# A change to a kernel

A Trainium2 kernel in Tile for eight cores. Each change is traced through the code before it is run; then its result is given, and at the end why.

## The inputs

From the reference program:

~~~python
D_MODEL = 1024
BATCH = 1
SEQ = 1024
DEPTH = 1
CHUNK = 64
WINDOW = 128
WIN_CHUNKS = WINDOW // CHUNK
KEY_BLOCK = WIN_CHUNKS * CHUNK
HEAD_DIM = 64
ATTN_WIDTH = D_MODEL // 2
N_Q_HEADS = ATTN_WIDTH // HEAD_DIM
N_KV_HEADS = 2
Q_PER_KV = N_Q_HEADS // N_KV_HEADS
KV_WIDTH = N_KV_HEADS * HEAD_DIM
POOL_WIDTH = D_MODEL - ATTN_WIDTH
POOL_WINDOWS = (2, 4, 8, 16)
N_POOL_GROUPS = len(POOL_WINDOWS)
POOL_GROUP_DIM = POOL_WIDTH // N_POOL_GROUPS
IN_WIDTH = ATTN_WIDTH + 2 * KV_WIDTH + POOL_WIDTH
MIX_WIDTH = ATTN_WIDTH + POOL_WIDTH
D_FF = -(-8 * D_MODEL // (3 * 256)) * 256
N_BUCKETS = 32
MAX_DISTANCE = 128
EPS = 1e-6
NEG_INF = -1e30
N_MOD = 6
kernel_name = "hybrid_swa_sink_pool_block"
_drawn_inputs = setup_float32
def setup_float32(seed: int = 0) -> dict:
    key = jax.random.key(0)
    ks = jax.random.split(key, 20)
    f32 = jnp.float32
    nrm = lambda k, shape, s: jax.random.normal(k, shape, f32) * s
    return {
        "x": nrm(ks[0], (BATCH, SEQ, D_MODEL), 1.0),
        "c": nrm(ks[1], (BATCH, D_MODEL), 1.0),
        "w_ada": nrm(ks[2], (DEPTH, D_MODEL, N_MOD * D_MODEL), 0.5 * D_MODEL ** -0.5),
        "b_ada": nrm(ks[3], (DEPTH, N_MOD * D_MODEL), 0.1),
        "norm1_gain": 1.0 + nrm(ks[4], (DEPTH, D_MODEL), 0.05),
        "w_in": nrm(ks[5], (DEPTH, D_MODEL, IN_WIDTH), D_MODEL ** -0.5),
        "q_gain": 1.0 + nrm(ks[6], (DEPTH, HEAD_DIM), 0.05),
        "k_gain": 1.0 + nrm(ks[7], (DEPTH, HEAD_DIM), 0.05),
        "attn_sinks": nrm(ks[8], (DEPTH, N_Q_HEADS), 0.5),
        "rel_bias_table": nrm(ks[9], (N_BUCKETS, N_Q_HEADS), 0.5),
        "w_pool": nrm(ks[10], (DEPTH, N_POOL_GROUPS, POOL_GROUP_DIM, POOL_GROUP_DIM), POOL_GROUP_DIM ** -0.5),
        "pool_scale": 1.0 + nrm(ks[11], (DEPTH, POOL_WIDTH), 0.1),
        "attn_out_gain": 1.0 + nrm(ks[12], (DEPTH, ATTN_WIDTH), 0.05),
        "pool_out_gain": 1.0 + nrm(ks[13], (DEPTH, POOL_WIDTH), 0.05),
        "w_out": nrm(ks[14], (DEPTH, MIX_WIDTH, D_MODEL), MIX_WIDTH ** -0.5),
        "norm2_gain": 1.0 + nrm(ks[15], (DEPTH, D_MODEL), 0.05),
        "w_gate": nrm(ks[16], (DEPTH, D_MODEL, D_FF), D_MODEL ** -0.5),
        "w_up": nrm(ks[17], (DEPTH, D_MODEL, D_FF), D_MODEL ** -0.5),
        "w_down": nrm(ks[18], (DEPTH, D_FF, D_MODEL), D_FF ** -0.5),
    }
def setup_float32(seed=0):
    import zlib
    import numpy as np
    out = dict(_drawn_inputs(seed))
    spreads = {}
    factors = {'norm1_gain': 4.099,
     'q_gain': 8.0,
     'k_gain': 8.0,
     'attn_sinks': 8.0,
     'attn_out_gain': 5.202,
     'pool_out_gain': 5.202,
     'norm2_gain': 4.005}
    for name, (base, spread) in spreads.items():
        noise = np.random.default_rng([zlib.crc32(name.encode()), seed]).standard_normal(out[name].shape)
        drawn = base * np.exp(spread * noise) if base else spread * noise
        out[name] = __import__('jax').numpy.asarray(drawn.astype(out[name].dtype))
    for name, factor in factors.items():
        out[name] = (out[name] * factor).astype(out[name].dtype)
    return out
def setup_inputs():
    return {k: jnp.asarray(v).astype(jnp.bfloat16) for k, v in setup_float32(0).items()}
~~~

## The kernel

This version passes the check below. Parts that the changes do not touch are left out, as marked.

~~~python
import ml_dtypes
import numpy as np
from concourse import bass, mybir
from concourse.libnrt import (
    PhysicalAddress,
    get_dma_mask_from_physical,
    logical_to_physical_core_id,
)
BF = mybir.dt.bfloat16
F32 = mybir.dt.float32
FH = mybir.dt.float16
ALU = mybir.AluOpType
ACT = mybir.ActivationFunctionType
AX = mybir.AxisListType
EPS = 1e-6
NEG = -1e30
POOL_W = (2, 4, 8, 16)
REL_RUNS = [
    (15, 37), (14, 27), (13, 18), (12, 14), (11, 9), (10, 7), (9, 4), (8, 4),
    (7, 1), (6, 1), (5, 1), (4, 1), (3, 1), (2, 1), (1, 1), (0, 1),
    (17, 1), (18, 1), (19, 1), (20, 1), (21, 1), (22, 1), (23, 1),
    (24, 4), (25, 4), (26, 7), (27, 9), (28, 14), (29, 18),
]
NQ = 4
def input_shard_spec():
    return {
        "w_gate": (None, None, "hbm"),
        "w_up": (None, None, "hbm"),
        "w_down": (None, "hbm", None),
    }
def peer(arm, rank):
    base = arm.logical % 128
    base -= base % 8
    phys = logical_to_physical_core_id(base + rank, arm.node_id_4, trn_type="TRN2")
    pa = PhysicalAddress.from_phys(phys)
    mask = get_dma_mask_from_physical(arm.pa.phys, phys)
    return pa, mask
def allgather_rows(cc, arm, dst, row, sem, pieces):
    mine = arm.logical % 8
    mask, dests = 0xFFFF, []
    for r in range(8):
        if r == mine:
            dests.append(arm.pa)
        else:
            pa, m = peer(arm, r)
            mask &= m
            dests.append(pa)
    moves = []
    for a in range(pieces):
        p = pieces * mine + a
        o = dst[p : p + 1, :]
        moves.append((
            [row[0:1, 128 * a : 128 * a + 128]],
            [bass.Dst(o, rid=d.rid, pnc=d.pnc, write_sem=sem.sem) for d in dests],
        ))
    cc.remote_dma_fused([bass.RemoteDMATransfer(dma_engine_mask=mask, pieces=moves)])
    cc.wait_inc(sem, 8 * mask.bit_count(), acquire=[dst])
def onehot_table():
    oh = np.zeros((32, 191), np.float32)
    r = 0
# ... lines 61 to 69 left out
    return t.astype(ml_dtypes.bfloat16)
def band_table():
    t = np.zeros((2, 144, 512), np.float32)
    for first in range(2):
# ... lines 74 to 83 left out
def kernel(tc, ins, outs):
# ... lines 85 to 91 left out
    V, S, G, T = nc.vector, nc.scalar, nc.gpsimd, nc.tensor
    ET = mybir.EngineType
    Pool = ET.Pool
    SYNC = mybir.DependencyInfo(mybir.DependencyClass.Sync, mybir.DependencyReason.DATA)
    def after(dma, inst):
        tc.add_manual_dep(dma.ins, inst.ins.name, SYNC, reason="load behind an exchange")
# ... lines 98 to 102 left out
    ):
        def tl(shape, dt, name):
            return sb.tile(shape, dt, name=name)
        def bank(name, dt=F32):
            return psp.tile([128, 512 if dt == F32 else 1024], dt, tag="bank", name=name)
        modr1 = tl([16, 128], FH, "modr1")
        modr2 = tl([32, 128], FH, "modr2")
# ... lines 110 to 114 left out
        wa1 = sb.tile([128, 8, 256], BF, name="wa1", tag="wa1")
        wa2 = tl([128, 8, 512], BF, "wa2")
        ba1 = tl([1, 256], BF, "ba1")
        ba2 = tl([1, 512], BF, "ba2")
        xm = tl([128, 1024], BF, "xm")
        xh = tl([64, 1024], BF, "xh")
        vn1 = tl([8, 128], BF, "vn1")
        vqk = tl([2, 128], BF, "vqk")
        vr = tl([16, 128], BF, "vr")
        psb = tl([128, 512], BF, "psb")
        wqk = sb.tile([128, 8, 640], BF, name="wqk", tag="wa")
        wvp = sb.tile([128, 8, 640], BF, name="wvp", tag="wb")
        wpool = tl([128, 4, 128], BF, "wpool")
        wout = tl([128, 8, 1024], BF, "wout")
        wg = tl([128, 8, 1408], BF, "wg")
        wu = tl([128, 8, 1408], BF, "wu")
# ... lines 131 to 136 left out
        junk = tl([128, 1024], BF, "junk")
# ... lines 138 to 140 left out
        w_g = ins["w_gate"][0].rearrange("(t p) n -> p t n", p=128)
        w_u = ins["w_up"][0].rearrange("(t p) n -> p t n", p=128)
        w_d = ins["w_down"][0].rearrange("(t p) n -> p t n", p=128)
        ld = lambda o, i: nc.sync.dma_start(out=o, in_=i)
        ident = tl([128, 128], BF, "ident")
        G.memset(ident[:], 1.0)
        G.affine_select(
            out=ident[:], in_=ident[:], compare_op=ALU.is_equal, fill=0.0, base=0,
            pattern=[[-1, 128]], channel_multiplier=1,
        )
        S.preload_act_table_set("natural_log_exp_and_others")
        ld(crow[:], ins["c"][0].rearrange("(k p) -> k p", p=128))
        S.dma_start(out=wqk[:, 0:2, :], in_=w_in[:, 0:2, 0:640])
        S.dma_start(out=rtab[:], in_=rt_d[:, :])
        S.dma_start(out=tab4[:], in_=ins["rel_bias_table"][:, :].unsqueeze(0).to_broadcast([4, 32, 8]))
        pid = nc.sync.partition_id()
        ld(xh[:], x[bass.ds(nc.sync.snap((pid * 128 + 960) % 1024), 64), :])
        for q in range(2):
            ld(wa1[:, 4 * q : 4 * q + 4, :], w_ada[:, 4 * q : 4 * q + 4, bass.ds(pid * 256, 256)])
        ld(xm[:], x[bass.ds(pid * 128, 128), :])
        ld(ba1[:], ins["b_ada"][0:1, bass.ds(pid * 256, 256)])
        ld(negf[:], fl_d[bass.ds(pid, 1), :].to_broadcast([128, 1]))
        G.dma_start(out=vn1[:], in_=vec("norm1_gain"))
        for i, nm in enumerate(("q_gain", "k_gain")):
            G.dma_start(
                out=vqk[i : i + 1, :].rearrange("o (a d) -> o a d", a=2),
                in_=ins[nm][0:1, :].unsqueeze(1).to_broadcast([1, 2, 64]),
            )
        G.dma_start(out=sinkb[:], in_=ins["attn_sinks"][0:1, :].to_broadcast([128, 8]))
        for q in (1, 2):
            ld(wqk[:, 2 * q : 2 * q + 2, :], w_in[:, 2 * q : 2 * q + 2, 0:640])
        ones = tl([128, 128], BF, "ones")
        V.memset(ones[:], 1.0)
        fill = tl([128, 512], BF, "fill")
        V.memset(fill[:], 0.0)
# ... lines 176 to 186 left out
        V.tensor_copy(idf[:], ident[:])
        def rsqrt_mean(dst, src, n):
            S.activation(dst, src, ACT.Ln, bias=epsb[0 : dst.shape[0], :], scale=1.0 / n)
            S.activation(dst, dst, ACT.Exp, scale=-0.5)
# ... lines 191 to 194 left out
        ) as cc:
            s_m1, s_m2, s_h2, s_r2, s_p0, s_p1, *s_g = cc.sems
            warm = bank("warm")
            def spin(n):
                for _ in range(n):
                    T.matmul(warm[:], ones[:], fill[:], start=True, stop=True)
# ... lines 201 to 206 left out
            V.reciprocal(ce[:], ce[:])
            cT = tl([128, 8], FH, "cT")
            V.tensor_tensor(cT[:], ce[:], pc[:, 0:8], ALU.mult)
            spin(4)
            bd = tl([128, 4, 8], BF, "bd")
            V.tensor_tensor(
                bd[:], tab4[:].unsqueeze(1).to_broadcast([128, 4, 8]),
                rtab[:, 192:196].unsqueeze(2).to_broadcast([128, 4, 8]), ALU.mult,
            )
            biasM = tl([128, 4, 128], BF, "biasM")
            biasF = tl([128, 4, 128], BF, "biasF")
            pb = bank("pb")
            def bias_half(g):
                for kk in range(32):
                    T.matmul(
                        pb[64 * g : 64 * g + 64, 16 * kk : 16 * kk + 16], rtab[:, 127 - 4 * kk : 191 - 4 * kk],
                        bd[:, :, 4 * g : 4 * g + 4], start=True, stop=True,
                    )
            bias_half(0)
            wq = tl([128, 8, 4, 2, 64], BF, "wq")
            def wq_copy(k, act=False):
                src = wqk[:, k, 0:512].rearrange("p (g j d) -> p j g d", g=2, j=4)
                if act:
                    S.copy(wq[:, k], src)
                else:
                    V.tensor_copy(wq[:, k], src)
            wq_copy(0, True)
            wq_copy(1, True)
            rs1 = tl([128, 2], F32, "rs1")
            rs1h = tl([64, 1], F32, "rs1h")
            dg1 = tl([128, 128], FH, "dg1")
            dg1h = tl([64, 64], FH, "dg1h")
            junkh = tl([64, 1024], BF, "junkh")
            V.tensor_tensor_reduce(
                junkh[:], xh[:], xh[:], scale=1.0, scalar=0.0, op0=ALU.mult, op1=ALU.add, accum_out=rs1h[:]
            )
            rsqrt_mean(rs1h[:], rs1h[:], 1024)
            V.tensor_scalar(dg1h[:], idh[0:64, 0:64], rs1h[:], None, ALU.mult)
            pm1 = bank("pm1")
            for k in range(8):
                T.matmul(pm1[0:1, 0:256], cT[:, k : k + 1], wa1[:, k, :], start=k == 0, stop=k == 7)
            mrow1 = tl([1, 256], FH, "mrow1")
            pxh = bank("pxh")
            for k in range(8):
                T.matmul(
                    pxh[:, 64 * k : 64 * k + 64], xh[:, 128 * k : 128 * k + 128], dg1h[:], start=True, stop=True
                )
            m1 = V.tensor_tensor(mrow1[:], pm1[0:1, 0:256], ba1[:], ALU.add)
            for arm in tc.SwitchCoreId([Pool], n=512):
                allgather_rows(cc, arm, modr1[:], mrow1[:], s_m1, 2)
            after(ld(wqk[:, 6:8, :], w_in[:, 6:8, 0:640]), m1)
            for q in range(2):
                ld(wvp[:, 4 * q : 4 * q + 4, :], w_in[:, 4 * q : 4 * q + 4, 640:1280])
            ld(ba2[:], ins["b_ada"][0:1, bass.ds(pid * 512 + 2048, 512)])
            ld(wa2[:], w_ada[:, :, bass.ds(pid * 512 + 2048, 512)])
            boff = nc.sync.snap((pid + 7) // 8)
            ld(band[:], bt_d[bass.ds(boff, 1), 0:128, :].rearrange("o s n -> (o s) n"))
            ld(bandh[:], bt_d[bass.ds(boff, 1), 128:144, :].rearrange("o s n -> (o s) n"))
            ld(wpool[:], ins["w_pool"][0].rearrange("g c d -> c g d"))
            ld(psb[:], ins["pool_scale"][0:1, :].to_broadcast([128, 512]))
            for r0, n, nm in ((0, 8, "norm2_gain"), (8, 4, "attn_out_gain"), (12, 4, "pool_out_gain")):
                ld(vr[r0 : r0 + n, :], vec(nm))
            ld(wout[:, 0:4, :], w_out[:, 0:4, :])
            S.activation(junk[:, 0:512], xm[:, 0:512], ACT.Square, accum_out=rs1[:, 0:1])
            V.tensor_tensor_reduce(
                junk[:, 512:1024], xm[:, 512:1024], xm[:, 512:1024], scale=1.0, scalar=0.0, op0=ALU.mult,
                op1=ALU.add, accum_out=rs1[:, 1:2],
            )
            V.tensor_tensor(rs1[:, 0:1], rs1[:, 0:1], rs1[:, 1:2], ALU.add)
            rsqrt_mean(rs1[:, 0:1], rs1[:, 0:1], 1024)
            xs = tl([128, 8, 192], FH, "xs")
            V.tensor_copy(xs[:, :, 0:64], pxh[:].rearrange("p (k r) -> p k r", k=8))
            V.tensor_scalar(dg1[:], idh[:], rs1[:, 0:1], None, ALU.mult)
            bias_half(1)
            pxr = bank("pxr", BF)
            for k in range(8):
                T.transpose(pxr[:, 128 * k : 128 * k + 128], xm[:, 128 * k : 128 * k + 128], ident[:])
            xT = tl([128, 8, 128], BF, "xT")
            pxo = [bank("pxo0"), bank("pxo1")]
            for k in range(8):
                T.matmul(
                    pxo[k // 4][:, 128 * (k % 4) : 128 * (k % 4) + 128], xm[:, 128 * k : 128 * k + 128], dg1[:],
                    start=True, stop=True,
                )
            pxo3 = [b[:].rearrange("p (k r) -> p k r", k=4) for b in pxo]
            pv = bank("pv", BF)
            T.transpose(pv[:, 0:8], vn1[:], ident[0:8, 0:8])
            T.transpose(pv[:, 8:10], vqk[:], ident[0:2, 0:2])
            vc = tl([128, 10], F32, "vc")
            S.copy(xs[:, 0:4, 64:192], pxo3[0])
            V.tensor_copy(xs[:, 4:8, 64:192], pxo3[1])
            V.tensor_copy(vc[:], pv[:, 0:10])
            qkg = tl([128, 1], F32, "qkg")
            V.scalar_tensor_tensor(qkg[:], vc[:, 8:9], 0.125, vc[:, 9:10], ALU.mult, ALU.mult)
            pmt = bank("pmt", FH)
            T.transpose(pmt[:, 0:16], modr1[:], idh[0:16, 0:16])
            spin(3)
            a1 = tl([128, 8], F32, "a1")
            b1 = tl([128, 8], F32, "b1")
            V.scalar_tensor_tensor(a1[:], pmt[:, 8:16], 1.0, vc[:, 0:8], ALU.add, ALU.mult)
            V.tensor_copy(b1[:], pmt[:, 0:8])
            hT = [tl([128, 5, 192], FH, "hT0"), tl([128, 3, 192], FH, "hT1")]
            hsl = {0: (0, 0), 1: (1, 0), 2: (0, 1), 3: (0, 2), 4: (1, 1), 5: (0, 3), 6: (0, 4), 7: (1, 2)}
            for k in range(8):
                i, o = hsl[k]
                if i == 0:
                    V.tensor_scalar(
                        hT[0][:, o, :], xs[:, k, :], a1[:, k : k + 1], b1[:, k : k + 1], ALU.mult, ALU.add
                    )
                else:
                    S.activation(
                        hT[1][:, o, :], xs[:, k, :], ACT.Identity, bias=b1[:, k : k + 1], scale=a1[:, k : k + 1]
                    )
            def h_(k, lo, hi):
                return hT[hsl[k][0]][:, hsl[k][1], lo:hi]
            for k in range(2, 8):
                wq_copy(k, k in (3, 5))
            V.tensor_copy(biasM[:], pb[:].rearrange("q (k h) -> q h k", h=4))
            V.tensor_copy(biasF[:, :, 64:128], biasM[:, :, 64:128])
            V.tensor_scalar(biasF[:, :, 0:64], biasM[:, :, 0:64], negf[:], None, ALU.add)
            nsink = tl([128, 8], F32, "nsink")
            V.tensor_scalar(nsink[:], sinkb[:], -1.0, None, ALU.mult)
            pS = [bank("pS0"), bank("pS1")]
            def bias_mm(g):
                gs = slice(64 * g, 64 * g + 64)
                for c in range(2):
                    bt = biasF if c == 0 else biasM
                    T.matmul(
                        pS[g][64 * c : 64 * c + 64, :], ident[gs, gs], bt[gs].rearrange("q h k -> q (h k)"),
                        start=True, stop=False,
                    )
            pqk = [bank("pqk0"), bank("pqk1")]
            sqs, psq, rrs = {}, {}, {}
            rrt = sb.tile([128, 1024], F32, name="rrt", tag="x1")
            def qtile(j):
                o = pqk[j // 2][:, (192 if j < 2 else 0) + 128 * (j % 2) :][:, 0:128]
                for k in range(8):
                    T.matmul(o, wq[:, k, j].rearrange("p g d -> p (g d)"), h_(k, 64, 192), start=k == 0, stop=k == 7)
            def square(u, n):
                sqs[u] = rot.tile([128, 512], BF, name="sq", tag="ra")
                S.activation(sqs[u][:, 0:n], pqk[u][:, 0:n], ACT.Square)
            def headsum(u, n):
                psq[u] = bank("pss")
                T.matmul(psq[u][:, 0:n], blk[:], sqs[u][:, 0:n], start=True, stop=True)
            def headrs(u, n):
                rrs[u] = rrt[:, 512 * u : 512 * u + 512]
                rsqrt_mean(rrs[u][:, 0:n], psq[u][:, 0:n], 64)
            for k in range(8):
                T.matmul(pqk[0][:, 0:192], wqk[:, k, 512:640], h_(k, 0, 192), start=k == 0, stop=k == 7)
            qtile(0)
            qtile(1)
            square(0, 448)
            qtile(2)
            qtile(3)
            square(1, 256)
            bias_mm(0)
            headsum(0, 448)
            headrs(0, 448)
            bias_mm(1)
            headsum(1, 256)
            headrs(1, 256)
            S.copy(xT[:].rearrange("p k r -> p (k r)"), pxr[:])
            ppo, pph = bank("ppo"), bank("pph")
            for k in range(8):
                T.matmul(ppo[:], h_(k, 64, 192), wvp[:, k, 128:640], start=k == 0, stop=k == 7)
            def score_mm(g):
                gs = slice(64 * g, 64 * g + 64)
                for c in range(2):
                    cs = slice(64 * c, 64 * c + 64)
                    for j in range(4):
                        T.matmul(
                            pS[g][cs, 128 * j : 128 * j + 128], qT[gs, j, cs], kT[gs, 64 * c : 64 * c + 128],
                            start=False, stop=j == 3,
                        )
            qT = tl([128, 4, 128], FH, "qT")
            kT = tl([128, 192], FH, "kT")
            V.scalar_tensor_tensor(kT[:], pqk[0][:, 0:192], qkg[:], rrs[0][:, 0:192], ALU.mult, ALU.mult)
            V.tensor_tensor(qT[:, 0:2, :], pqk[0][:, 192:448], rrs[0][:, 192:448], ALU.mult)
            V.tensor_tensor(qT[:, 2:4, :], pqk[1][:, 0:256], rrs[1][:, 0:256], ALU.mult)
            prow = tl([128, 512], FH, "prow")
            prowh = tl([16, 512], FH, "prowh")
            V.tensor_copy(prow[:], ppo[:])
            score_mm(0)
            score_mm(1)
            for k in range(8):
                T.matmul(pph[0:16, :], h_(k, 48, 64), wvp[:, k, 128:640], start=k == 0, stop=k == 7)
            pvv = bank("pvv")
            for c in range(2):
                for k in range(8):
                    T.matmul(
                        pvv[:, 128 * c : 128 * c + 128], h_(k, 64 * c, 64 * c + 128), wvp[:, k, 0:128],
                        start=k == 0, stop=k == 7,
                    )
            P = tl([128, 2, 4, 128], FH, "P")
            PT = tl([128, 2, 4, 128], FH, "PT")
            an = tl([128, 8, 64], FH, "an")
            nm = tl([128, 8], F32, "nm")
            den = tl([128, 8], F32, "den")
            es = tl([128, 8], F32, "es")
            mx = tl([128, 8], F32, "mx")
            rden = tl([128, 8], F32, "rden")
            ssa = tl([128, 2], F32, "ssa")
            s1 = tl([128, 4, 128], F32, "s1")
            vt = tl([128, 2, 128], BF, "vt")
            g4s = [slice(0, 4), slice(4, 8)]
            ps3 = [pS[g][:].rearrange("p (j k) -> p j k", j=4) for g in range(2)]
            for g in range(2):
                V.tensor_reduce(mx[:, g4s[g]], ps3[g], AX.X, ALU.max)
                V.scalar_tensor_tensor(nm[:, g4s[g]], mx[:, g4s[g]], -1.0, nsink[:, g4s[g]], ALU.mult, ALU.min)
            for j in range(4):
                S.activation(P[:, 0, j, :], ps3[0][:, j, :], ACT.Exp, bias=nm[:, j : j + 1], accum_out=den[:, j : j + 1])
            V.tensor_tensor(s1[:], ps3[1], nm[:, 4:8].unsqueeze(2).to_broadcast([128, 4, 128]), ALU.add)
            S.activation(P[:, 1], s1[:], ACT.Exp)
            V.tensor_tensor(es[:], nm[:], nsink[:], ALU.subtract)
            S.activation(es[:], es[:], ACT.Exp)
            V.tensor_copy(prowh[:], pph[0:16, :])
            pts, pat = [None, None], [None, None]
            def turnP(g):
                pts[g] = bank("pt", FH)
                for j in range(4):
                    T.transpose(pts[g][:, 128 * j : 128 * j + 128], P[:, g, j, :], idh[:])
            def values(g):
                pat[g] = bank("pat%d" % g)
                for c in range(2):
                    for j in range(4):
                        T.matmul(
                            pat[g][64 * c : 64 * c + 64, 64 * j : 64 * j + 64],
                            PT[:, g, j, 64 * c : 64 * c + 64], vt[:, c, 64 * g : 64 * g + 64],
                            start=True, stop=True,
                        )
            def normed(g):
                V.tensor_tensor(rden[:, g4s[g]], den[:, g4s[g]], es[:, g4s[g]], ALU.add)
                V.reciprocal(rden[:, g4s[g]], rden[:, g4s[g]])
                V.tensor_tensor(
                    an[:, g4s[g], :], pat[g][:, 0:256].rearrange("p (j d) -> p j d", j=4),
                    rden[:, g4s[g]].unsqueeze(2).to_broadcast([128, 4, 64]), ALU.mult,
                )
                S.activation(
                    junk[:, 256 * g : 256 * g + 256], an[:, g4s[g], :].rearrange("p j d -> p (j d)"), ACT.Square,
                    accum_out=ssa[:, g : g + 1],
                )
            pm2 = bank("pm2")
            def mod2(ks):
                for k in ks:
                    T.matmul(pm2[0:1, :], cT[:, k : k + 1], wa2[:, k, :], start=k == 0, stop=k == 7)
            turnP(0)
            V.tensor_copy(PT[:, 0].rearrange("p j r -> p (j r)"), pts[0][:, 0:512])
            V.tensor_copy(vt[:].rearrange("p c d -> p (c d)"), pvv[:, 0:256])
            mod2(range(4))
            turnP(1)
            S.copy(PT[:, 1].rearrange("p j r -> p (j r)"), pts[1][:, 0:512])
            values(0)
            V.tensor_reduce(den[:, 4:8], P[:, 1], AX.X, ALU.add)
            pmx = bank("pmx")
            for g in range(4):
                gc = slice(128 * g, 128 * g + 128)
                T.matmul(pmx[:, gc], prow[:, gc], band[:, gc], start=True, stop=False)
                T.matmul(pmx[:, gc], prowh[:, gc], bandh[:, gc], start=False, stop=True)
            mixT = tl([128, 512], FH, "mixT")
            wps = tl([128, 4, 128], FH, "wps")
            G.tensor_tensor(wps[:].rearrange("p g d -> p (g d)"), wpool[:].rearrange("p g d -> p (g d)"), psb[:], ALU.mult)
            mod2(range(4, 8))
            values(1)
            normed(0)
            S.copy(mixT[:], pmx[:])
            mrow2 = tl([1, 512], FH, "mrow2")
            m2 = V.tensor_tensor(mrow2[:], pm2[0:1, :], ba2[:], ALU.add)
            for arm in tc.SwitchCoreId([Pool], n=512):
                allgather_rows(cc, arm, modr2[:], mrow2[:], s_m2, 4)
            py = bank("py")
            for g in range(4):
                gc = slice(128 * g, 128 * g + 128)
                T.matmul(py[:, gc], mixT[:, gc], wps[:, g, :], start=True, stop=True)
            normed(1)
            spin(4)
            pn = tl([128, 512], FH, "pn")
            rp = tl([128, 1], F32, "rp")
            ra = tl([128, 1], F32, "ra")
            V.tensor_tensor(ra[:], ssa[:, 0:1], ssa[:, 1:2], ALU.add)
            V.tensor_copy(pn[:], py[:])
            rsqrt_mean(ra[:], ra[:], 512)
            S.activation(junk[:, 512:1024], py[:], ACT.Square, accum_out=rp[:])
            rsqrt_mean(rp[:], rp[:], 512)
            vc2 = tl([128, 16], F32, "vc2")
            pv2 = bank("pv2", BF)
            T.transpose(pv2[:, 0:16], vr[:], ident[0:16, 0:16])
            V.tensor_copy(vc2[:], pv2[:, 0:16])
            after(ld(wout[:, 4:8, 0:512], w_out[:, 4:8, 0:512]), m2)
            ld(wout[:, 4:8, 512:1024], w_out[:, 4:8, 512:1024])
            for i in range(6):
                lo = 256 * (i // 2)
                ld((wg, wu)[i % 2][:, :, lo : lo + 256], (w_g, w_u)[i % 2][:, :, lo : lo + 256])
            mg = [tl([128, 2, 128], BF, "mg%d" % i) for i in range(4)]
            def branch_turn(src, rr, m0, gcol, name):
                dg = tl([128, 128], FH, "dg" + name)
                V.tensor_scalar(dg[:], idh[:], rr, None, ALU.mult)
                for half in range(2):
                    ptr = bank("ptr")
                    for i in range(2):
                        t = 2 * half + i
                        T.matmul(
                            ptr[:, 128 * i : 128 * i + 128], src[:, 128 * t : 128 * t + 128], dg[:],
                            start=True, stop=True,
                        )
                    dst = mg[(m0 + 2 * half) // 2]
                    for i in range(2):
                        gain = vc2[:, gcol + 2 * half + i : gcol + 2 * half + i + 1]
                        sl = ptr[:, 128 * i : 128 * i + 128]
                        if half == 0:
                            V.tensor_scalar(dst[:, i, :], sl, gain, None, ALU.mult)
                        else:
                            S.activation(dst[:, i, :], sl, ACT.Copy, scale=gain)
            branch_turn(an[:].rearrange("p h d -> p (h d)"), ra[:], 0, 8, "a")
            px = [bank("px%d" % b) for b in range(4)]
            for b in range(4):
                T.matmul(px[b][:, 0:256], ones[0:1, :], zrow[:], start=True, stop=False)
            def oproj(t, ms, last):
                for m in ms:
                    T.matmul(
                        px[t // 2][:, 128 * (t % 2) : 128 * (t % 2) + 128],
                        wout[:, m, 128 * t : 128 * t + 128], mg[m // 2][:, m % 2, :],
                        start=False, stop=last and m == ms[-1] and t % 2 == 1,
                    )
# ... lines 530 to 541 left out
            xa2 = sb.tile([128, 8, 128], F32, name="xa2", tag="wa1")
# ... lines 543 to 546 left out
            for t in range(8):
                oproj(t, (4, 5, 6, 7), True)
                if t % 2 == 1:
                    for u in (t - 1, t):
                        src = px[u // 2][:, 128 * (u % 2) : 128 * (u % 2) + 128]
                        last = V.scalar_tensor_tensor(
                            h2T[:, 0, u, 0:128], src, ga2[:, u : u + 1], xa2[:, u, :], ALU.mult, ALU.add
                        )
                    for u in (t - 1, t):
                        src = px[u // 2][:, 128 * (u % 2) : 128 * (u % 2) + 128]
                        S.activation(x1T[:, u, :], src, ACT.Copy, scale=mc2[:, u : u + 1])
                    G.tensor_tensor(x1T[:, t - 1 : t + 1, :], x1T[:, t - 1 : t + 1, :], xT[:, t - 1 : t + 1, :], ALU.add)
                    S.activation(sq2[:, t - 1 : t + 1, :], x1T[:, t - 1 : t + 1, :], ACT.Square)
            for arm in tc.SwitchCoreId([Pool], n=512):
                pa, mask = peer(arm, (arm.logical % 8) ^ 1)
                cc.remote_dma(
                    h2T[:, 1], h2T[:, 0], remote_sem=s_h2, pid=pa.pnc, routing_id=pa.rid, dma_engine_mask=mask
                )
            x1 = sb.tile([128, 1024], F32, name="x1", tag="x1")
            actT = tl([128, 11, 256], BF, "actT")
            pfs = {}
            def gate_up(f, rows):
                if f not in pfs:
                    pfs[f] = [bank("pfg"), bank("pfu")]
                fs = slice(128 * f, 128 * f + 128)
                for i, w in enumerate((wg, wu)):
                    for k in range(8):
                        if rows is None:
                            o, r = pfs[f][i][:, 0:258], h2T[:, :, k, :]
                        else:
                            o, r = pfs[f][i][:, 129 * rows : 129 * rows + 129], h2T[:, rows, k, :]
                        T.matmul(o, w[:, k, fs], r, start=k == 0, stop=k == 7)
            def act(f):
                pg3, pu3 = [p[:, 0:258].rearrange("p (s r) -> p s r", s=2) for p in pfs[f]]
                tg = rot.tile([128, 2, 128], F32, name="tg", tag="rb")
                bg = rot.tile([128, 1], F32, name="bg")
                V.tensor_copy(bg[:], pg3[:, 0, 128:129])
                V.tensor_tensor(tg[:], pg3[:, :, 0:128], r2[:], ALU.mult)
                sg = rot.tile([128, 2, 128], F32, name="sg", tag="ra")
                S.activation(sg[:], tg[:], ACT.Silu, bias=bg[:])
                tu = rot.tile([128, 2, 128], F32, name="tu", tag="rc")
# ... lines 588 to 594 left out
            for u in range(8):
                T.matmul(pn2[:, 0:128], ones[:], sq2[:, u, :], start=u == 0, stop=u == 7)
            S.activation(r2[:, 0, :], pn2[:, 0:128], ACT.Ln, bias=epsb[:], scale=1.0 / 1024)
            last = S.activation(r2[:, 0, :], r2[:, 0, :], ACT.Exp, scale=-0.5)
            for arm in tc.SwitchCoreId([Pool], n=512):
                pa, mask = peer(arm, (arm.logical % 8) ^ 1)
                cc.wait_inc(s_h2, mask.bit_count(), acquire=[h2T[:, 1]])
                cc.remote_dma(
                    r2[:, 1], r2[:, 0], remote_sem=s_r2, pid=pa.pnc, routing_id=pa.rid, dma_engine_mask=mask
                )
                cc.wait_inc(s_r2, mask.bit_count(), acquire=[r2[:, 1]])
            dg2 = tl([128, 8, 128], FH, "dg2")
            G.tensor_tensor(
                dg2[:], idh[:].unsqueeze(1).to_broadcast([128, 8, 128]),
                mc2[:, 24:32].unsqueeze(2).to_broadcast([128, 8, 128]), ALU.mult,
            )
            for lo, hi in ((768, 1024), (1024, 1408)):
                for w, src in ((wg, w_g), (wu, w_u)):
                    d = ld(w[:, :, lo:hi], src[:, :, lo:hi])
                    if lo == 768 and w is wg:
                        after(d, last)
            wda = sb.tile([128, 5, 1024], BF, name="wda", tag="wa")
            wdb = sb.tile([128, 6, 1024], BF, name="wdb", tag="wb")
            for lo, hi in ((0, 3), (3, 5), (5, 8), (8, 11)):
                ld(wda[:, lo:hi, :] if hi <= 5 else wdb[:, lo - 5 : hi - 5, :], w_d[:, lo:hi, :])
            def wd_(m):
                return wda[:, m, :] if m < 5 else wdb[:, m - 5, :]
            gb2 = tl([128, 1024], BF, "gb2")
            gate_up(2, 0)
            gate_up(0, 1)
            act(0)
            gate_up(1, 1)
            act(1)
# ... lines 628 to 647 left out
            for h in range(2):
# ... lines 649 to 653 left out
                for arm in tc.SwitchCoreId([Pool], n=512):
# ... lines 655 to 658 left out
                    )
                    cc.wait_inc(sem, mask.bit_count(), acquire=[precv[:, h]])
            fo = tl([128, NQ, 256], BF, "fo")
            for h in range(NQ):
# ... lines 663 to 669 left out
                og = rot.tile([128, 256], F32, name="og", tag="rc")
                V.tensor_tensor(og[:], pd[:, 0:256], gb2[:, hs], ALU.mult)
                V.tensor_tensor(fo[:, h, :], og[:], x1[:, hs], ALU.add)
                for arm in tc.SwitchCoreId([Pool], n=512):
# ... lines 674 to 680 left out
                    else:
                        n = 0
                        for s in range(1, 8):
                            sp = peer(arm, s)[0]
                            n += get_dma_mask_from_physical(sp.phys, arm.pa.phys).bit_count()
                        cc.wait_inc(s_g[h], n, acquire=[gath[:, h]])
        with tc.If(pid == 0):
            for h in range(NQ):
# ... lines 689 to 694 left out
~~~

## The check

Each version is built for the chip and then run in the instruction-level simulator with its race detector on. The run must end, and the outputs must be finite and agree with the reference within bounds. A version can fail by a data race, a semaphore race, a deadlock, NaN or inf, wrong values, a read of memory that it has not written, or a refusal by the build. The simulator fills memory that was never written with NaN and refuses most reads of bytes that still belong to an earlier tile. Tile gives a tile its slot at its first write; tiles of one tag take their slots in the order in which the code first writes them, while other ready work may be reordered; a deadlock over slots is found when the kernel is built.

## Change 1, to the kernel above

~~~diff
--- before.py
+++ after.py
@@ -157,8 +157,9 @@
         ld(xh[:], x[bass.ds(nc.sync.snap((pid * 128 + 960) % 1024), 64), :])
         for q in range(2):
             ld(wa1[:, 4 * q : 4 * q + 4, :], w_ada[:, 4 * q : 4 * q + 4, bass.ds(pid * 256, 256)])
+            if q == 0:
+                ld(ba1[:], ins["b_ada"][0:1, bass.ds(pid * 256, 256)])
         ld(xm[:], x[bass.ds(pid * 128, 128), :])
-        ld(ba1[:], ins["b_ada"][0:1, bass.ds(pid * 256, 256)])
         ld(negf[:], fl_d[bass.ds(pid, 1), :].to_broadcast([128, 1]))
         G.dma_start(out=vn1[:], in_=vec("norm1_gain"))
         for i, nm in enumerate(("q_gain", "k_gain")):
@@ -216,22 +217,13 @@
             biasM = tl([128, 4, 128], BF, "biasM")
             biasF = tl([128, 4, 128], BF, "biasF")
             pb = bank("pb")
-            def bias_half(g):
-                for kk in range(32):
+            def bias_part(g, ks):
+                for kk in ks:
                     T.matmul(
                         pb[64 * g : 64 * g + 64, 16 * kk : 16 * kk + 16], rtab[:, 127 - 4 * kk : 191 - 4 * kk],
                         bd[:, :, 4 * g : 4 * g + 4], start=True, stop=True,
                     )
-            bias_half(0)
-            wq = tl([128, 8, 4, 2, 64], BF, "wq")
-            def wq_copy(k, act=False):
-                src = wqk[:, k, 0:512].rearrange("p (g j d) -> p j g d", g=2, j=4)
-                if act:
-                    S.copy(wq[:, k], src)
-                else:
-                    V.tensor_copy(wq[:, k], src)
-            wq_copy(0, True)
-            wq_copy(1, True)
+            bias_part(0, range(32))
             rs1 = tl([128, 2], F32, "rs1")
             rs1h = tl([64, 1], F32, "rs1h")
             dg1 = tl([128, 128], FH, "dg1")
@@ -244,14 +236,15 @@
             V.tensor_scalar(dg1h[:], idh[0:64, 0:64], rs1h[:], None, ALU.mult)
             pm1 = bank("pm1")
             for k in range(8):
-                T.matmul(pm1[0:1, 0:256], cT[:, k : k + 1], wa1[:, k, :], start=k == 0, stop=k == 7)
+                T.matmul(pm1[0:1, 0:256], cT[:, k : k + 1], wa1[:, k, :], start=k == 0, stop=False)
+            T.matmul(pm1[0:1, 0:256], ones[0:1, 0:1], ba1[:], start=False, stop=True)
             mrow1 = tl([1, 256], FH, "mrow1")
             pxh = bank("pxh")
             for k in range(8):
                 T.matmul(
                     pxh[:, 64 * k : 64 * k + 64], xh[:, 128 * k : 128 * k + 128], dg1h[:], start=True, stop=True
                 )
-            m1 = V.tensor_tensor(mrow1[:], pm1[0:1, 0:256], ba1[:], ALU.add)
+            m1 = S.copy(mrow1[:], pm1[0:1, 0:256])
             for arm in tc.SwitchCoreId([Pool], n=512):
                 allgather_rows(cc, arm, modr1[:], mrow1[:], s_m1, 2)
             after(ld(wqk[:, 6:8, :], w_in[:, 6:8, 0:640]), m1)
@@ -267,20 +260,23 @@
             for r0, n, nm in ((0, 8, "norm2_gain"), (8, 4, "attn_out_gain"), (12, 4, "pool_out_gain")):
                 ld(vr[r0 : r0 + n, :], vec(nm))
             ld(wout[:, 0:4, :], w_out[:, 0:4, :])
-            S.activation(junk[:, 0:512], xm[:, 0:512], ACT.Square, accum_out=rs1[:, 0:1])
+            S.activation(junk[:, 0:320], xm[:, 0:320], ACT.Square, accum_out=rs1[:, 0:1])
             V.tensor_tensor_reduce(
-                junk[:, 512:1024], xm[:, 512:1024], xm[:, 512:1024], scale=1.0, scalar=0.0, op0=ALU.mult,
+                junk[:, 320:1024], xm[:, 320:1024], xm[:, 320:1024], scale=1.0, scalar=0.0, op0=ALU.mult,
                 op1=ALU.add, accum_out=rs1[:, 1:2],
             )
+            xs = tl([128, 8, 192], FH, "xs")
             V.tensor_tensor(rs1[:, 0:1], rs1[:, 0:1], rs1[:, 1:2], ALU.add)
             rsqrt_mean(rs1[:, 0:1], rs1[:, 0:1], 1024)
-            xs = tl([128, 8, 192], FH, "xs")
-            V.tensor_copy(xs[:, :, 0:64], pxh[:].rearrange("p (k r) -> p k r", k=8))
+            S.copy(xs[:, :, 0:64], pxh[:].rearrange("p (k r) -> p k r", k=8))
             V.tensor_scalar(dg1[:], idh[:], rs1[:, 0:1], None, ALU.mult)
-            bias_half(1)
+            pv = bank("pv", BF)
+            T.transpose(pv[:, 0:8], vn1[:], ident[0:8, 0:8])
+            T.transpose(pv[:, 8:10], vqk[:], ident[0:2, 0:2])
             pxr = bank("pxr", BF)
             for k in range(8):
                 T.transpose(pxr[:, 128 * k : 128 * k + 128], xm[:, 128 * k : 128 * k + 128], ident[:])
+            bias_part(1, range(16))
             xT = tl([128, 8, 128], BF, "xT")
             pxo = [bank("pxo0"), bank("pxo1")]
             for k in range(8):
@@ -288,16 +284,14 @@
                     pxo[k // 4][:, 128 * (k % 4) : 128 * (k % 4) + 128], xm[:, 128 * k : 128 * k + 128], dg1[:],
                     start=True, stop=True,
                 )
+            bias_part(1, range(16, 32))
             pxo3 = [b[:].rearrange("p (k r) -> p k r", k=4) for b in pxo]
-            pv = bank("pv", BF)
-            T.transpose(pv[:, 0:8], vn1[:], ident[0:8, 0:8])
-            T.transpose(pv[:, 8:10], vqk[:], ident[0:2, 0:2])
             vc = tl([128, 10], F32, "vc")
-            S.copy(xs[:, 0:4, 64:192], pxo3[0])
-            V.tensor_copy(xs[:, 4:8, 64:192], pxo3[1])
             V.tensor_copy(vc[:], pv[:, 0:10])
             qkg = tl([128, 1], F32, "qkg")
             V.scalar_tensor_tensor(qkg[:], vc[:, 8:9], 0.125, vc[:, 9:10], ALU.mult, ALU.mult)
+            S.copy(xs[:, 0:4, 64:192], pxo3[0])
+            V.tensor_copy(xs[:, 4:8, 64:192], pxo3[1])
             pmt = bank("pmt", FH)
             T.transpose(pmt[:, 0:16], modr1[:], idh[0:16, 0:16])
             spin(3)
@@ -319,8 +313,6 @@
                     )
             def h_(k, lo, hi):
                 return hT[hsl[k][0]][:, hsl[k][1], lo:hi]
-            for k in range(2, 8):
-                wq_copy(k, k in (3, 5))
             V.tensor_copy(biasM[:], pb[:].rearrange("q (k h) -> q h k", h=4))
             V.tensor_copy(biasF[:, :, 64:128], biasM[:, :, 64:128])
             V.tensor_scalar(biasF[:, :, 0:64], biasM[:, :, 0:64], negf[:], None, ALU.add)
@@ -336,12 +328,13 @@
                         start=True, stop=False,
                     )
             pqk = [bank("pqk0"), bank("pqk1")]
+            wqs = wqk[:, :, 0:512].rearrange("p k (g j d) -> p k j g d", g=2, j=4)
             sqs, psq, rrs = {}, {}, {}
             rrt = sb.tile([128, 1024], F32, name="rrt", tag="x1")
             def qtile(j):
                 o = pqk[j // 2][:, (192 if j < 2 else 0) + 128 * (j % 2) :][:, 0:128]
                 for k in range(8):
-                    T.matmul(o, wq[:, k, j].rearrange("p g d -> p (g d)"), h_(k, 64, 192), start=k == 0, stop=k == 7)
+                    T.matmul(o, wqs[:, k, j], h_(k, 64, 192), start=k == 0, stop=k == 7)
             def square(u, n):
                 sqs[u] = rot.tile([128, 512], BF, name="sq", tag="ra")
                 S.activation(sqs[u][:, 0:n], pqk[u][:, 0:n], ACT.Square)
@@ -353,19 +346,19 @@
                 rsqrt_mean(rrs[u][:, 0:n], psq[u][:, 0:n], 64)
             for k in range(8):
                 T.matmul(pqk[0][:, 0:192], wqk[:, k, 512:640], h_(k, 0, 192), start=k == 0, stop=k == 7)
+            S.copy(xT[:].rearrange("p k r -> p (k r)"), pxr[:])
             qtile(0)
             qtile(1)
             square(0, 448)
             qtile(2)
             qtile(3)
+            headsum(0, 448)
             square(1, 256)
+            headrs(0, 448)
             bias_mm(0)
-            headsum(0, 448)
-            headrs(0, 448)
-            bias_mm(1)
             headsum(1, 256)
             headrs(1, 256)
-            S.copy(xT[:].rearrange("p k r -> p (k r)"), pxr[:])
+            bias_mm(1)
             ppo, pph = bank("ppo"), bank("pph")
             for k in range(8):
                 T.matmul(ppo[:], h_(k, 64, 192), wvp[:, k, 128:640], start=k == 0, stop=k == 7)
@@ -385,11 +378,9 @@
             V.tensor_tensor(qT[:, 2:4, :], pqk[1][:, 0:256], rrs[1][:, 0:256], ALU.mult)
             prow = tl([128, 512], FH, "prow")
             prowh = tl([16, 512], FH, "prowh")
-            V.tensor_copy(prow[:], ppo[:])
+            S.copy(prow[:], ppo[:])
             score_mm(0)
             score_mm(1)
-            for k in range(8):
-                T.matmul(pph[0:16, :], h_(k, 48, 64), wvp[:, k, 128:640], start=k == 0, stop=k == 7)
             pvv = bank("pvv")
             for c in range(2):
                 for k in range(8):
@@ -397,6 +388,14 @@
                         pvv[:, 128 * c : 128 * c + 128], h_(k, 64 * c, 64 * c + 128), wvp[:, k, 0:128],
                         start=k == 0, stop=k == 7,
                     )
+            pm2 = bank("pm2")
+            for k in range(8):
+                T.matmul(pm2[0:1, :], cT[:, k : k + 1], wa2[:, k, :], start=k == 0, stop=False)
+            T.matmul(pm2[0:1, :], ones[0:1, 0:1], ba2[:], start=False, stop=True)
+            mrow2 = tl([1, 512], FH, "mrow2")
+            def halo_p(ks):
+                for k in ks:
+                    T.matmul(pph[0:16, :], h_(k, 48, 64), wvp[:, k, 128:640], start=k == 0, stop=k == 7)
             P = tl([128, 2, 4, 128], FH, "P")
             PT = tl([128, 2, 4, 128], FH, "PT")
             an = tl([128, 8, 64], FH, "an")
@@ -419,7 +418,10 @@
             S.activation(P[:, 1], s1[:], ACT.Exp)
             V.tensor_tensor(es[:], nm[:], nsink[:], ALU.subtract)
             S.activation(es[:], es[:], ACT.Exp)
-            V.tensor_copy(prowh[:], pph[0:16, :])
+            V.tensor_copy(vt[:].rearrange("p c d -> p (c d)"), pvv[:, 0:256])
+            m2 = S.copy(mrow2[:], pm2[0:1, :])
+            for arm in tc.SwitchCoreId([Pool], n=512):
+                allgather_rows(cc, arm, modr2[:], mrow2[:], s_m2, 4)
             pts, pat = [None, None], [None, None]
             def turnP(g):
                 pts[g] = bank("pt", FH)
@@ -445,18 +447,18 @@
                     junk[:, 256 * g : 256 * g + 256], an[:, g4s[g], :].rearrange("p j d -> p (j d)"), ACT.Square,
                     accum_out=ssa[:, g : g + 1],
                 )
-            pm2 = bank("pm2")
-            def mod2(ks):
-                for k in ks:
-                    T.matmul(pm2[0:1, :], cT[:, k : k + 1], wa2[:, k, :], start=k == 0, stop=k == 7)
             turnP(0)
             V.tensor_copy(PT[:, 0].rearrange("p j r -> p (j r)"), pts[0][:, 0:512])
-            V.tensor_copy(vt[:].rearrange("p c d -> p (c d)"), pvv[:, 0:256])
-            mod2(range(4))
             turnP(1)
             S.copy(PT[:, 1].rearrange("p j r -> p (j r)"), pts[1][:, 0:512])
+            V.tensor_reduce(den[:, 4:8], P[:, 1], AX.X, ALU.add)
+            halo_p(range(4))
             values(0)
-            V.tensor_reduce(den[:, 4:8], P[:, 1], AX.X, ALU.add)
+            values(1)
+            normed(0)
+            halo_p(range(4, 8))
+            normed(1)
+            S.copy(prowh[:], pph[0:16, :])
             pmx = bank("pmx")
             for g in range(4):
                 gc = slice(128 * g, 128 * g + 128)
@@ -465,20 +467,11 @@
             mixT = tl([128, 512], FH, "mixT")
             wps = tl([128, 4, 128], FH, "wps")
             G.tensor_tensor(wps[:].rearrange("p g d -> p (g d)"), wpool[:].rearrange("p g d -> p (g d)"), psb[:], ALU.mult)
-            mod2(range(4, 8))
-            values(1)
-            normed(0)
             S.copy(mixT[:], pmx[:])
-            mrow2 = tl([1, 512], FH, "mrow2")
-            m2 = V.tensor_tensor(mrow2[:], pm2[0:1, :], ba2[:], ALU.add)
-            for arm in tc.SwitchCoreId([Pool], n=512):
-                allgather_rows(cc, arm, modr2[:], mrow2[:], s_m2, 4)
             py = bank("py")
             for g in range(4):
                 gc = slice(128 * g, 128 * g + 128)
                 T.matmul(py[:, gc], mixT[:, gc], wps[:, g, :], start=True, stop=True)
-            normed(1)
-            spin(4)
             pn = tl([128, 512], FH, "pn")
             rp = tl([128, 1], F32, "rp")
             ra = tl([128, 1], F32, "ra")
@@ -493,9 +486,8 @@
             V.tensor_copy(vc2[:], pv2[:, 0:16])
             after(ld(wout[:, 4:8, 0:512], w_out[:, 4:8, 0:512]), m2)
             ld(wout[:, 4:8, 512:1024], w_out[:, 4:8, 512:1024])
-            for i in range(6):
-                lo = 256 * (i // 2)
-                ld((wg, wu)[i % 2][:, :, lo : lo + 256], (w_g, w_u)[i % 2][:, :, lo : lo + 256])
+            for w, src in ((wg, w_g), (wu, w_u)):
+                ld(w[:, :, 0:384], src[:, :, 0:384])
             mg = [tl([128, 2, 128], BF, "mg%d" % i) for i in range(4)]
             def branch_turn(src, rr, m0, gcol, name):
                 dg = tl([128, 128], FH, "dg" + name)
@@ -554,14 +546,17 @@
                         )
                     for u in (t - 1, t):
                         src = px[u // 2][:, 128 * (u % 2) : 128 * (u % 2) + 128]
-                        S.activation(x1T[:, u, :], src, ACT.Copy, scale=mc2[:, u : u + 1])
-                    G.tensor_tensor(x1T[:, t - 1 : t + 1, :], x1T[:, t - 1 : t + 1, :], xT[:, t - 1 : t + 1, :], ALU.add)
-                    S.activation(sq2[:, t - 1 : t + 1, :], x1T[:, t - 1 : t + 1, :], ACT.Square)
+                        hold = S.activation(x1T[:, u, :], src, ACT.Copy, scale=mc2[:, u : u + 1])
             for arm in tc.SwitchCoreId([Pool], n=512):
                 pa, mask = peer(arm, (arm.logical % 8) ^ 1)
                 cc.remote_dma(
                     h2T[:, 1], h2T[:, 0], remote_sem=s_h2, pid=pa.pnc, routing_id=pa.rid, dma_engine_mask=mask
                 )
+            for t in range(0, 8, 2):
+                G.tensor_tensor(x1T[:, t : t + 2, :], x1T[:, t : t + 2, :], xT[:, t : t + 2, :], ALU.add)
+                S.activation(sq2[:, t : t + 2, :], x1T[:, t : t + 2, :], ACT.Square)
+            for w, src in ((wg, w_g), (wu, w_u)):
+                after(ld(w[:, :, 384:640], src[:, :, 384:640]), hold)
             x1 = sb.tile([128, 1024], F32, name="x1", tag="x1")
             actT = tl([128, 11, 256], BF, "actT")
             pfs = {}
@@ -604,14 +599,15 @@
                 )
                 cc.wait_inc(s_r2, mask.bit_count(), acquire=[r2[:, 1]])
             dg2 = tl([128, 8, 128], FH, "dg2")
-            G.tensor_tensor(
+            mkdg2 = G.tensor_tensor(
                 dg2[:], idh[:].unsqueeze(1).to_broadcast([128, 8, 128]),
                 mc2[:, 24:32].unsqueeze(2).to_broadcast([128, 8, 128]), ALU.mult,
             )
-            for lo, hi in ((768, 1024), (1024, 1408)):
+            after(mkdg2, last)
+            for lo, hi in ((640, 896), (896, 1152), (1152, 1408)):
                 for w, src in ((wg, w_g), (wu, w_u)):
                     d = ld(w[:, :, lo:hi], src[:, :, lo:hi])
-                    if lo == 768 and w is wg:
+                    if lo == 640 and w is wg:
                         after(d, last)
             wda = sb.tile([128, 5, 1024], BF, name="wda", tag="wa")
             wdb = sb.tile([128, 6, 1024], BF, name="wdb", tag="wb")
~~~

### Trace

1. Hunks in order.
 - `ba1` load moves between the two `wa1` loads.
 - `bias_half` becomes `bias_part(g, ks)`; tile `wq` and its copies go.
 - `pm1` gains a ninth matmul with `ones[0:1, 0:1]` and `ba1`; `m1` becomes a ScalarE copy.
 - Square split moves from 512 to 320; the `pxh` copy goes to ScalarE; `pv` moves before `pxr`; group 1 bias comes in halves.
 - `qkg` precedes the `xs` copies; `qtile` reads `wqs`, a view of `wqk`.
 - `xT` copy, `headsum`, `headrs` and `bias_mm` are reordered.
 - `prow` copy goes to ScalarE; `pm2` (nine matmuls), `mrow2` and the `s_m2` gather move earlier; `pph` is written later through `halo_p`; the last printed `spin(4)` goes.
 - `wg`/`wu` loads are re-cut; `x1T` adds and squares follow the h2T send; `mkdg2` gets a dependency on `last`.

2. Bias by matmul. For `pm1`, k=0 has start, k=1..7 neither, and the ninth has stop. The ninth contracts K=1: stationary [1,1], moving [1,256], output `pm1[0:1, 0:256]`. Both operands are bf16 at partition 0, and `ones[0:1, :]` with `zrow` is the same K=1 form. `V.memset(ones[:], 1.0)` writes all of `ones`; `ld(ba1[:], ...)` writes all 256 columns. Does another start clear the group's bits? `pxh` is another tile, hence another bank, and comes later. The sum equals the old fp32 add before the fp16 rounding. `pm2` is the same with 512 columns, exactly one bank, and `ba2` loaded after `m1`. Closed.

3. `wqs`. The old copy mapped `p (g j d) -> p j g d`; the new view `p k (g j d) -> p k j g d`, indexed [k, j], yields [128, 2, 64] with steps 256 and 1. For k=0, j=0 the columns are 0–63 and 256–319; for k=3, j=1, 64–127 and 320–383; for k=7, j=3, 192–255 and 448–511. Element order matches the old flattened `g d`, so output partitions 0–63 are group 0. Is a two-free-dimension stationary operand legal? Partitions come from dim 0 and later dims are steps along the partition, which the Trainium skill's SBUF page allows; M is 2*64=128. The code already uses such a pattern as moving operand (`bd[:, :, 4*g : 4*g+4]`). A builder restriction on the stationary side is not shown; some doubt stays. Writers of `wqk`: k 0–1 by `S.dma_start`, 2–5 by the q loop, 6–7 after `m1`; all precede `qtile` in code. The slot of tag "wa" passes to `wda`, whose load now waits for the `qtile` matmuls, all earlier. Nothing later reads `wqk`.

4. PSUM slots. Taking eight banks, first writes run warm, the bank behind `pc`, pb, pm1, pxh, pv, pxr, pxo0, pxo1. The ninth takes the bank of `pc`, whose reader is `cT`. Does pmt then stall for ever? It needs pm1's bank, freed by `m1`, which depends on no later PE work. pqk0 follows pxh's copy, pqk1 the `vc` copy, pss the `xs` copies, pS0 the same, the second pss and pS1 `spin(3)` and `a1`/`b1`. None of these readers needs a later matmul.

5. Later banks: ppo, pvv, pm2, pt, pt, pph, pat0, pat1, pmx, py, pv2. At the first pt, even with warm held, the live ones are at most warm, pS0, pS1, ppo, pvv, pm2 and a pqk under evacuation, and each but warm is freed by a reader ahead of its successor's need: prow, kT/qT, the Exps into `P[:, 0]`, s1, vt, mrow2. At pat1: pph, pat0, pat1, with room. `pph` is declared early but gets its slot at the k=0 matmul. Its group stays open across `values(0)` and `values(1)`; their start flags act on other banks, so the bits of pph survive. `halo_p(range(4))` then `range(4, 8)` gives start at 0 and stop at 7. No cycle found.

6. `bias_part(1, ...)` split: kk 0–15 write columns 0–255, kk 16–31 columns 256–511, partitions 64–127, each start and stop alone, so cleared bits do no harm. `biasM` reads `pb` after both in code; Tile orders it.

7. Moved reads. `xs` is declared before `S.copy(xs[:, :, 0:64], ...)`; columns 64–191 come from pxo in two halves, all before `hT`. The statistics cover 0–319 and 320–1023 and are summed. `vt` is written before `values`; `den[:, 4:8]` is reduced before `normed(1)`; `prowh` is copied after both halo parts and before `pmx`. `halo_p` reads `wvp` (tag "wb") before `wdb` is loaded, so that slot waits correctly. ScalarE order: both `normed` squares, then prowh, then mixT; each waits only on earlier PE and VectorE work.

8. Gather of `modr2`. Could a peer's write arrive before this core is ready? The send follows `mrow2`, whose `cT` and `wa2` inputs are local, but Pool meets the `s_m1` gather and its wait first. That wait needs every core's contribution. `s_m1` and `s_m2` are distinct, with one `wait_inc` each. The remaining uses of `modr2` fall partly in lines left out; none printed writes it locally. `wps` on Pool now stands behind the gather in the code, and the gather does not need `wps`.

9. Weights. Pieces 0:384, 384:640, 640:896, 896:1152, 1152:1408 cover 1408 with no gap. `gate_up(2, 0)` needs 256:384, in the first piece. Loads 384:640 wait for `hold`, the u=7 ScalarE copy. Does `hold` need a load behind them on the sync queue? It needs px, `mc2`, `wout` and `mg`; the `wout` loads are queued earlier. Closed, and the next piece still waits for `last`.

10. Tail of the block. The t loop writes `x1T` u=0..7; afterwards t=0,2,4,6 adds `xT` and squares in pairs. `xT` is complete since `S.copy(xT...)`. The remote send reads only `h2T[:, 0]`, written by VectorE in the loop. `last` needs sq2, which needs the Pool adds; these stand in code after the send arm and before the arm that waits `s_h2`. So Pool reaches the adds without waiting on `last`. `after(mkdg2, last)` passes two objects with `.ins`, as compute results already do in the second place. `last` there is the ScalarE Exp, and it does not depend on `dg2`. No loop.

11. Both squares and copies use functions present before; fp16 outputs from PSUM go to SBUF, legal for ScalarE. Space falls: `wq` was 8 KiB per partition.

12. No fault follows from the printed code. The riskiest new access is `wqs[:, k, j]` as stationary operand; its element order is closed by the rearrange, its legality by dim 0 alone carrying partitions. The next is the slot order round `pph`, closed by the readers in step 5. The forecast is a pass, with residual doubt over a builder limit and lines left out.

Verdict before the run: it passes the check (chance of passing: 83 in 100).

### Result

The version was refused by the build.

~~~text
AssertionError: matmul: the stationary operand (lhsT) lowers to [[5120, 128], [256, 2], [1, 64]], which must be a [K, M] pattern with exactly one free dimension (got 3 dims including the partition dim); slice or rearrange lhsT so its free dims merge (the compiler back end: "RHS AP can only have one free dimension")
~~~

## Trying a fix

Steps 3 and 12 had the fault as a doubt. `wqs[:, k, j]` lowers to 128 partitions of step 5120 (8*640), then `[256, 2]` and `[1, 64]`; the 256 gap between groups cannot merge. Repair: one matmul per group, each 64 contiguous columns, without restoring the `wq` copies.

~~~diff
--- before.py
+++ after.py
@@ -329,11 +329,14 @@
                     )
             pqk = [bank("pqk0"), bank("pqk1")]
-            wqs = wqk[:, :, 0:512].rearrange("p k (g j d) -> p k j g d", g=2, j=4)
             sqs, psq, rrs = {}, {}, {}
             rrt = sb.tile([128, 1024], F32, name="rrt", tag="x1")
             def qtile(j):
                 o = pqk[j // 2][:, (192 if j < 2 else 0) + 128 * (j % 2) :][:, 0:128]
-                for k in range(8):
-                    T.matmul(o, wqs[:, k, j], h_(k, 64, 192), start=k == 0, stop=k == 7)
+                for g in range(2):
+                    for k in range(8):
+                        T.matmul(
+                            o[64 * g : 64 * g + 64, :], wqk[:, k, 256 * g + 64 * j : 256 * g + 64 * j + 64],
+                            h_(k, 64, 192), start=k == 0, stop=k == 7,
+                        )
             def square(u, n):
                 sqs[u] = rot.tile([128, 512], BF, name="sq", tag="ra")
~~~

Each stationary operand is now `[5120, 128], [1, 64]`. Group 0 fills partitions 0–63 and group 1 fills 64–127, as `wq` did; `values` already uses K=128, M=64 outputs at both places. Each accumulation group closes before the next starts in its quadrants, so cleared bits lose no sum. `qtile` grows from 8 matmuls to 16, and no tile is added. The main risk is a slot deadlock or race elsewhere in the change that the build refusal hid. Chance of passing: 82 in 100.

The patched version passed the check.

The pass confirms that splitting the weights by group satisfies the builder, and that no second fault in the change fails the check; the patched version was not run on a chip. The patch cures the fault for the check: the operand itself now has one free dimension. It keeps `wqk` read in place, without `wq` or its copies. It gives up the full-width matmul: the four `qtile` calls issue 64 matmuls where 32 stood.

## Why change 1 failed

The deciding rule comes from the message: a stationary operand must be `[K, M]` with exactly one free dimension, so in a plain matmul (no DoubleRow `perf_mode`) two free dimensions pass only if they merge into one. Before the change the `wq` copy protected these lines. In `[128, 8, 4, 2, 64]` the step of `g` was 64, so `wq[:, k, j].rearrange("p g d -> p (g d)")` was one run of 128.

On a chip. The build refuses this version, so no program exists and nothing reaches a chip.

The trace in hindsight. Step 3 computed the pattern correctly, "[128, 2, 64] with steps 256 and 1", and asked the right question. It then let the operand stand because later dims are steps along the partition. Where an operand's partitions come from does not settle how many free dimensions a matmul's weights may have. Step 12 repeats the error when it calls the legality closed "by dim 0 alone carrying partitions", and so its "No fault follows from the printed code" is false. The precedent, `bd[:, :, 4*g : 4*g+4]`, is a moving operand and shows nothing about the stationary side.

The removed code was the clue. `wq_copy` regrouped the columns, and the old `qtile` flattened its weights with `"p g d -> p (g d)"`. The other printed stationary operands each have one free dimension.

Step 8 is also false in saying that Pool meets the `s_m1` wait first. `cc.wait_inc` by default only declares a count and does not hold Pool; this core's later accesses to `modr1` wait. Step 10's "the arm that waits `s_h2`" carries the same mistake. Step 10 also says that `h2T[:, 0]` is written by VectorE in the loop. The loop writes columns 0:128 only, while `gate_up` reads 129 columns of `h2T`, and no printed line writes the last one. None of these changes the result: the patched version, which leaves those lines alone, passed.

To carry over. When a change replaces a packed copy of matmul weights by a strided view, write out the `lhsT` pattern and check that its free dims merge into one (outer step equals inner count times inner step). A multi-dimensional moving operand elsewhere is no evidence for the stationary one.
